# A change to a kernel

A Trainium2 kernel in raw Bass. Each change is traced through the code before it is run; then its result is given, and at the end why.

## The inputs

From the reference program:

~~~python
D_MODEL = 1024
BATCH = 1
SEQ = 512
DEPTH = 2
GRID_W = 64
EPS = 1e-6
Q_BLOCK = 128
ROPE_THETA = 10000.0
NEG_INF = -1e30
N_GROUPS = 4
GROUP_WIDTH = D_MODEL // N_GROUPS
MIX_WIDTH = N_GROUPS * GROUP_WIDTH
D_FF = 256 * ((8 * D_MODEL // 3 + 255) // 256)
NA_HEAD_DIM = 64
NA_HEADS = GROUP_WIDTH // NA_HEAD_DIM
NA_KH = 8
NA_KW = 16
MLA_HEADS = 4
MLA_V = GROUP_WIDTH // MLA_HEADS
MLA_NOPE = 64
MLA_ROPE = 32
MLA_Q_RANK = D_MODEL // 4
MLA_KV_RANK = D_MODEL // 8
DIFF_HEADS = 4
DIFF_V = GROUP_WIDTH // DIFF_HEADS
DIFF_QK = DIFF_V // 2
GQA_HEADS = 4
GQA_KV_HEADS = 2
GQA_DIM = GROUP_WIDTH // GQA_HEADS
T5_BUCKETS = 32
T5_MAX_DIST = 128
A_IN = 3 * NA_HEADS * NA_HEAD_DIM
B_IN = MLA_Q_RANK + MLA_KV_RANK + MLA_ROPE
C_IN = 3 * DIFF_HEADS * DIFF_V
D_IN = (GQA_HEADS + 2 * GQA_KV_HEADS) * GQA_DIM
IN_WIDTH = A_IN + B_IN + C_IN + D_IN
IN_SPLITS = [A_IN, A_IN + B_IN, A_IN + B_IN + C_IN]
DEPTH_2 = 1
D_MIX = D_MODEL
D_GROUP = D_MIX // 4
HEAD_DIM = 64
def setup_inputs(seed=0):
    out = dict(first_inputs(seed))
    for name, value in second_inputs(seed + 1).items():
        if name != "x":
            out[name + "_2"] = value
    return out
def setup_inputs(seed=0):
    import zlib
    import numpy as np
    out = dict(_drawn_inputs(seed))
    spreads = {}
    factors = {'na_q_norm': 2.801,
     'na_k_norm': 3.006,
     'mla_q_lat_norm': 3.06,
     'mla_q_norm': 3.273,
     'mla_k_norm': 2.911,
     'diff_q_norm': 3.804,
     'diff_k_norm': 3.815,
     'gqa_q_norm': 3.039,
     'b_forget_2': 46.28,
     'rwkv_w2_2': 8.0,
     'rwkv_a0_2': 4.501,
     'rwkv_a2_2': 4.441,
     'rwkv_ln_g_2': 5.867,
     'rwkv_ln_b_2': 8.0,
     'lru_conv_b_2': 4.053,
     'lru_b_a_2': 64.0,
     'lru_b_x_2': 50.524}
    for name, (base, spread) in spreads.items():
        noise = np.random.default_rng([zlib.crc32(name.encode()), seed]).standard_normal(out[name].shape)
        drawn = base * np.exp(spread * noise) if base else spread * noise
        out[name] = jnp.asarray(drawn.astype(out[name].dtype))
    for name, factor in factors.items():
        out[name] = (out[name] * factor).astype(out[name].dtype)
    return out
~~~

## The kernel

This version passes the check below. Parts that the changes do not touch are left out, as marked.

~~~python
from contextlib import ExitStack
import numpy as np
import concourse.bass as bass
from concourse import mybir
F32 = mybir.dt.float32
F32R = mybir.dt.float32r
ALU = mybir.AluOpType
ACT = mybir.ActivationFunctionType
AX = mybir.AxisListType
P = 128
D = 1024
S = 512
DEPTH = 2
GRID_W = 64
EPS = 1e-6
NEG = -1e30
G = D // 4
F = 256 * ((8 * D // 3 + 255) // 256)
KD = D // P
KF = F // P
T = S // P
HEADS = 4
HD = G // HEADS
NA_KH, NA_KW = 8, 16
# ... lines 25 to 45 left out
assert sum(w for _, w in IN_CHUNKS) == IN_W and G == PW == Q_RANK
# ... lines 47 to 68 left out
NA_M = 2 * NA_KH - 2
def attention_pairs():
    tiles = range(T)
# ... lines 72 to 77 left out
    rest, last = diff[2 * T:], list(mla)
# ... lines 79 to 103 left out
TURNS = ([("na", t, None) for t in range(T)] + [("lat", t, None) for t in range(T)] +
# ... lines 105 to 107 left out
TURNS.sort(key=lambda x: -1 if x[2] is None else x[2])
# ... lines 109 to 118 left out
def nth(step, first, every, n):
    k, rest = divmod(step - first, every)
# ... lines 121 to 126 left out
def turn_bank(n):
    kind, j, _ = TURNS[n]
# ... lines 129 to 131 left out
RW_LORA = 32
# ... lines 133 to 135 left out
FORGET = 4 * G
SB_AT = FORGET + HEADS
RW_AT = SB_AT + 4 * G
LORA_AT = RW_AT + 3 * G
RG_AT = LORA_AT + 2 * RW_LORA
# ... lines 141 to 155 stand in the diff
IN2_TOK = [m for m, x in enumerate(IN2_STEPS) if x[1] == "tok"]
IN2_FEAT = [m for m, x in enumerate(IN2_STEPS) if x[1] != "tok"]
# ... lines 158 to 163 stand in the diff
                  ("lru_conv_b_2", 2), ("lru_b_a_2", 2), ("lru_b_x_2", 2), ("lru_lambda_2", 2), ("b_forget_2", 1)):
    COLS2[_name] = sum(n for _, n in COLS2.values()), _n
N_COLS2 = sum(n for _, n in COLS2.values())
CHUNK = HD
N_CHUNK = S // CHUNK
LEVELS = 6
assert 1 << LEVELS == CHUNK
# ... lines 171 to 191 stand in the diff
def norm_at(l, j):
    return 1 + 3 * l + j
# ... lines 194 to 196 left out
def build_program(nc, A, out):
    ctx = ExitStack()
    with ctx:
# ... lines 200 to 206 left out
        def sem(name):
            return ctx.enter_context(nc.semaphore(name))
        xT = sb("xT", [P, KD, S])
        h_hi_at = place[0]
        h_hi = sb("h_hi", [P, KD, S], F32R)
        h_lo_at = place[0]
        h_lo = sb("h_lo", [P, KD, S], F32R)
        spare = sb("spare", [P, 4, S], F32, h_lo_at + 4 * (KD - 4) * S)
        wide_at = place[0]
        wide = sb("wide", [P, KF * S])
# ... lines 217 to 219 left out
        work = sb("work", [P, KF * S])
# ... lines 221 to 226 left out
        probs = sb("probs", [P, 2, S])
        probsT = sb("probsT", [P, 2, S])
# ... lines 229 to 262 left out
        mix_rows = mixed[:, :, :, :].rearrange("p a t n -> p (a t n)").rearrange("p (j s) -> p j s", j=4)
# ... lines 264 to 274 left out
        banks = ctx.enter_context(nc.psum_tensor("bank", [P, 8 * S], F32))
        bank = [banks[:, b * S:(b + 1) * S] for b in range(8)]
        def two_banks(b):
            return banks[:, b * S:(b + 2) * S].rearrange("p (j s) -> p j s", j=2)
        SCORE, TURNED, MIXED, MISC = 0, 2, 4, 6
# ... lines 280 to 374 left out
        t5_flat = t5_bias[:, :, :].rearrange("p h n -> p (h n)")
        na_flat = na_bias[:, :, :].rearrange("p h n -> p (h n)")
        def tiles(flat, j, n):
            return flat[:, j * S:(j + n) * S].rearrange("p (j s) -> p j s", j=n)
        def tokens(flat, j):
            return flat[:, j * S:(j + 2) * S].rearrange("p (t n) -> p t n", t=T)
        def small(name):
            a, n = SMALL[name]
            return na_flat[:, a:a + n]
        def col2(name, j=0, n=1, rows_=P):
            a = COLS2[name][0] + j
            return cols2[0:rows_, a:a + n]
        feat2 = tiles(wide, 0, KF)
        rw_raw = tiles(t5_flat, 0, 7)
        spare_hi = sb("spare_hi", [P, 4, S], F32, h_hi_at + 4 * 2 * S)
# ... lines 390 to 417 stand in the diff
        mix_flat = mixed[:, :, :, :].rearrange("p a t n -> p (a t n)")
# ... lines 419 to 426 left out
        small_loaded = sem("small_loaded")
        cols2_loaded = sem("cols2_loaded")
        in2_done = sem("in2_done")
        in2_tok = sem("in2_tok")
        in2_feat = sem("in2_feat")
        lru_hi = sem("lru_hi")
# ... lines 433 to 444 left out
        turn2 = sem("turn2")
        turn2_copied = sem("turn2_copied")
# ... lines 447 to 463 left out
        lru_done = sem("lru_done")
# ... lines 465 to 471 left out
        kk_root = sem("kk_root")
# ... lines 473 to 478 stand in the diff
        centred = sem("centred")
# ... lines 480 to 507 left out
        def parts(at, k, n, a=0):
# ... lines 509 to 624 left out
        def _(pe):
# ... lines 626 to 771 left out
            def attention(l):
                pe.wait_ge(proj_copied, at_layer(l, N_PROJ, N_PROJ))
                for step in range(N_STEPS):
# ... lines 775 to 786 left out
                    if 0 <= p < N_P:
                        single = PAIRS[p][0] == "diff"
                        if single:
                            pe.wait_ge(pair_ready, at_layer(l, len(DIFF), DIFF.index(p) + 1))
# ... lines 791 to 858 left out
            def project2():
# ... lines 860 to 865 stand in the diff
                        else:
                            pe.wait_ge(in2_feat, IN2_FEAT.index(m - 4) + 1)
# ... lines 868 to 871 left out
                    else:
                        last = product(bank[m % 4][:, :], w_parts(slot(DEPTH, n), KD, P if kind == "lora" else G,
                                                                  slice(t * P, (t + 1) * P)), h_parts(), KD, ready)
                    last.then_inc(in2_done, 1)
                    if m == 0:
# ... lines 877 to 882 stand in the diff
                        pe.wait_ge(turn2_copied, n - 2 - TURN2_RWKV + 1)
                    else:
                        m = n - 2 if n - 2 < TURN2_RWKV else n - 2 - 2 * T
                        pe.wait_ge(y_split, at_layer(DEPTH, 2 * len(MIXERS), m + 1))
                for j, part in enumerate(parts):
                    last = pe.transpose(bank[MISC + n % 2][:, j * P:(j + 1) * P], part, ident[:, :])
                last.then_inc(turn2, 1)
            def lru_gate_products(ct):
# ... lines 891 to 894 left out
                for g, name in enumerate(("w_a", "w_x")):
                    for par in range(2):
                        rows_ = slice(par * HD, (par + 1) * HD)
# ... lines 898 to 900 left out
            def rwkv_rates(ct):
# ... lines 902 to 907 left out
                for g in range(2):
                    rows_ = slice(g * RW_LORA, (g + 1) * RW_LORA)
# ... lines 910 to 912 left out
            def rwkv_key_sums():
                pe.wait_ge(kk_sq, 1)
                pe.wait_ge(rates_ready, 2)
# ... lines 916 to 931 stand in the diff
                    u = step
                    if u < N_FOX:
# ... lines 934 to 955 left out
                    if 0 <= u < N_FOX:
# ... lines 957 to 960 left out
                        for t in range(i + 1):
                            last = pe.matmul(bank[MIXED + u % 2][:, 0:P], probsT[:, u % 2, t * P:(t + 1) * P],
# ... lines 963 to 969 stand in the diff
                    if u < N_FOX:
# ... lines 971 to 975 left out
                        pe.matmul(bank[SCORE + u % 2][:, 0:n], feat2[b:b + HD, SQ_T + h // 2, i * P:(i + 1) * P],
                                  feat2[b:b + HD, SK_T + h // 2, 0:n], start=True, stop=True).then_inc(sb_scores, 1)
# ... lines 978 to 987 left out
                    if 0 <= u < N_FOX:
# ... lines 989 to 992 left out
                        else:
                            pe.wait_ge(fox_taken, N_FOX - 1 + u)
# ... lines 995 to 1004 left out
            def rwkv_turns(t):
                pe.wait_ge(rw_feats, 1)
# ... lines 1007 to 1027 stand in the diff
                        for half in range(2):
                            t0 = (2 * e + ci) * P + half * HD
                            cut, rows_ = slice(t0, t0 + HD), slice(half * HD, (half + 1) * HD)
                            for j, left in enumerate((rw_beta, rw_kappa)):
                                o = j * 2 * P + ci * P + pair * HD
                                for par in range(2):
                                    feat = slice(par * HD, (par + 1) * HD)
# ... lines 1035 to 1037 left out
            def halves(to, left, right):
                for z, unit in enumerate(UNITS):
                    for half in range(2):
                        rows_ = slice(half * HD, (half + 1) * HD)
                        last = pe.matmul(to[rows_, unit_cut(z)], left(rows_, z, *unit), right(rows_, z, *unit),
                                         start=True, stop=True)
                return last
            def rwkv_inverses():
# ... lines 1046 to 1052 stand in the diff
                    halves(bank[LEVEL_U[e]], lambda r, z, *_: level_T[r, e, unit_cut(z)], lambda r, *_: ident[r, r])\
                        .then_inc(level_u[e], 1)
                pe.wait_ge(centred, 1)
                pe.wait_ge(y_split, at_layer(DEPTH, 2 * len(MIXERS), 4))
                for e in range(2):
                    halves(bank[MISC + e],
                           lambda r, z, par, ci, pair: pairs_a[e][r, par, (4 + 2 * ci + pair) * HD:(5 + 2 * ci + pair) * HD],
                           lambda r, z, par, ci, pair: vc_tok[r, 2 * e + ci, unit_cut(2 * pair + par)]).then_inc(fromv_done, 1)
# ... lines 1061 to 1078 left out
                for e in range(2):
                    pe.wait_ge(inverse_ready[e], LEVELS)
                    for z, (par, ci, pair) in enumerate(UNITS):
                        for half in range(2):
                            rows_, o = slice(half * HD, (half + 1) * HD), unit_cut(2 * ci + pair)
# ... lines 1084 to 1088 left out
            def rwkv_out(c, h):
                e, ci, pair, par = c // 2, c % 2, h // 2, h % 2
                o, z = 2 * ci + pair, 4 * par + 2 * ci + pair
                sums = []
                for half in range(2):
                    rows_, g = slice(half * HD, (half + 1) * HD), 2 * c + half
# ... lines 1095 to 1106 left out
            def rwkv_states():
                for g in range(N_CHUNK):
                    c, half = divmod(g, 2)
                    e, ci = divmod(c, 2)
                    rows_ = slice(half * HD, (half + 1) * HD)
# ... lines 1112 to 1116 left out
                    if g:
                        pe.wait_ge(state_ready, g)
                        for par, pair, z, _ in units:
                            feat = slice(par * HD, (par + 1) * HD)
# ... lines 1121 to 1173 left out
        def _(act):
# ... lines 1175 to 1306 left out
            def turn_copy(l, n):
                kind, t, _ = TURNS[n]
                act.wait_ge(turned, at_layer(l, N_TURNED, n + 1))
                whole = bank[MISC + turn_bank(n)]
                if kind == "up":
                    a, w = ((MQ_AT, HEADS * QKD), (KV_AT, HEADS * P))[t % 2]
                    act.copy(proj[:, t // 2, a:a + w], whole[:, 0:w]).then_inc(up_copied, 1)
                    return
                b = whole[:, :].rearrange("p (j s) -> p j s", j=4)
                cut = slice(t * P, (t + 1) * P)
                if kind == "lat":
                    for j in range(2):
                        act.activation(lat_T[j][:, cut], b[:, j, :], ACT.Copy, scale=col("mla_q_lat_norm", j))
                    last = act.activation(lat_T[2][:, cut], b[:, 2, :], ACT.Copy, scale=col("mla_kv_lat_norm"))
                elif kind == "gqa":
                    last = act.copy(qk_T[:, GQ_T:GQ_T + 3, cut], b[:, 0:3, :])
                elif kind == "mla":
                    o = mk_tile(l) if t % 2 else MQ_T
                    last = act.copy(qk_T[0:QKD, o:o + HEADS, t // 2 * P:(t // 2 + 1) * P], b[0:QKD])
                else:
                    o = NA_T if kind == "na" else DF_T
                    act.activation(qk_T[:, o:o + 2, cut], b[:, 0:2, :], ACT.Copy, scale=col(kind + "_q_norm"))
                    last = act.activation(qk_T[:, o + 2:o + 4, cut], b[:, 2:4, :], ACT.Copy, scale=col(kind + "_k_norm"))
                last.then_inc(turn_copied, 1)
# ... lines 1331 to 1393 left out
            def forget_logs():
                act.wait_ge(forget_in, 1)
                act.activation(forget_abs, forget, ACT.Abs)
                act.drain()
                act.activation(forget_abs, forget_abs, ACT.Exp, scale=-1.0)
                act.drain()
                act.activation(forget_abs, forget_abs, ACT.Ln, bias=1.0).then_inc(forget_ln, 1)
            def project2():
                norm_root(norm_at(DEPTH - 1, NEXT_NORM), DEPTH - 1)
                act.wait_ge(diag_ready, spread_at(DEPTH - 1, NEXT_NORM) + 1)
                for m, (n, kind, at, t) in enumerate(IN2_STEPS):
                    act.wait_ge(in2_done, m + 1)
# ... lines 1406 to 1424 stand in the diff
                act.drain()
# ... lines 1426 to 1440 left out
            def lru_roots():
                act.wait_ge(lru_room, 1)
                for ct in range(2):
                    last = act.activation(lru_t[:, ct, :], lru_t[:, ct, :], ACT.Sqrt)
                last.then_inc(lru_root, 1)
# ... lines 1446 to 1452 stand in the diff
            def rwkv_sigmoids(ct):
# ... lines 1454 to 1457 left out
            def rwkv_key_root():
                act.wait_ge(kk_least, 1)
                inverse_root(rw_norm, rw_norm).then_inc(kk_root, 1)
            def rwkv_decays():
                act.wait_ge(decay_logs, 1)
# ... lines 1463 to 1478 stand in the diff
                    u = step
                    if u < N_FOX:
# ... lines 1481 to 1487 left out
                    if u >= 0:
                        n = (FOX_UNITS[u][1] + 1) * P
                        act.wait_ge(fox_turned, u + 1)
# ... lines 1491 to 1497 stand in the diff
                    if u < N_FOX:
# ... lines 1499 to 1509 left out
                    if 0 <= u < N_FOX:
# ... lines 1511 to 1514 left out
                        act.activation(probs[:, u % 2, 0:n], sb_rest[:, u % 2, 0:n], ACT.Exp).then_inc(sb_probs, 1)
                    u = step - 2
                    if u >= 0:
# ... lines 1518 to 1521 left out
                        act.copy(probsT[:, u % 2, 0:n], bank[TURNED + u % 2][:, 0:n]).then_inc(sb_T, 1)
                    beside_stick(step)
            def mixed_copies(m, k):
                for j in range(2):
                    act.wait_ge(turn2, m + j + 1)
                    act.copy(h_hi[:, k + j, :], bank[MISC + (m + j) % 2][:, :]).then_inc(y_hi_ready, 1)
            def beside_stick(step):
# ... lines 1529 to 1531 left out
                if t is not None:
                    for j, (x, y) in enumerate(((v_tok, alpha_tok), (beta_tok, kappa_tok))):
                        m = TURN2_RWKV + 2 * t + j
                        act.wait_ge(turn2, m + 1)
                        act.copy(x[:, t, :], bank[MISC + m % 2][:, 0:G])
                        act.copy(y[:, t, :], bank[MISC + m % 2][:, G:2 * G]).then_inc(turn2_copied, 1)
            def out_root(t):
                act.wait_ge(y_done, t + 1)
                act.activation(y_sq, bank[RW_Y[t % 2]][:, 0:G], ACT.Square).then_inc(yn_sq, 1)
                act.wait_ge(yn_mean, t + 1)
                inverse_root(gn_rs[:, t, :], gn_ms[:, t, :]).then_inc(yn_root, 1)
            def rwkv():
                for e in range(2):
                    act.wait_ge(fromv_done, e + 1)
                    act.copy(from_v[:, e, :], bank[MISC + e][:, :]).then_inc(fromv_ready, 1)
                for v in range(1, LEVELS):
                    for e in range(2):
                        act.wait_ge(level_u[e], v + 1)
                        act.copy(level_U[:, e, :], bank[LEVEL_U[e]][:, :]).then_inc(level_u_ready[e], 1)
# ... lines 1551 to 1558 left out
                    out_root(t)
# ... lines 1560 to 1567 stand in the diff
            mixed_copies(TURN2_STICK, 2)
            rwkv()
# ... lines 1570 to 1578 left out
        def _(dve):
# ... lines 1580 to 1598 left out
            def second_part(first, k, x):
                dve.wait_ge(h_hi_ready, first + k + 1)
                dve.tensor_tensor(h_lo[:, k, :], x, h_hi[:, k, :].bitcast(F32), ALU.subtract).then_inc(h_ready, 1)
# ... lines 1602 to 1617 left out
            def mean_of_squares(n):
                dve.wait_ge(ssq_ready, n + 1)
                dve.tensor_scalar(mean_sq[:, :], bank[MISC][:, 0:T], 1.0 / D, EPS, ALU.mult, ALU.add).then_inc(mean_ready, 1)
# ... lines 1621 to 1643 left out
            def norm_out(l):
                for k in range(KD):
                    last = dve.scalar_tensor_tensor(xT[:, k, :], xT[:, k, :], col("final_norm", k), rstd_in,
                                                    ALU.mult, ALU.mult)
                last.then_inc(x_ready, 1)
                dve.drain()
            def final_tile(k):
# ... lines 1651 to 1657 left out
                for j in (0, 1) if k == 1 else (k,):
                    dve.tensor_scalar(xT[:, j, :], xT[:, j, :], col2("final_g_2", j), None, ALU.mult).then_inc(y_scaled, 1)
# ... lines 1660 to 2046 left out
            for l in range(DEPTH):
# ... lines 2048 to 2050 left out
                attention(l)
                mix_out(l)
# ... lines 2053 to 2058 stand in the diff
                dve.drain()
                dve.tensor_tensor_scan(forget_cum, forget_abs, forget, 0.0, ALU.mult, ALU.add)
# ... lines 2061 to 2068 stand in the diff
                        scale = HD ** -0.5 if at in (FQ_T, SQ_T) else 1.0
                        last = dve.scalar_tensor_tensor(feat2[:, at + t, :], b[:, :], scale, rstd, ALU.mult, ALU.mult)
                    elif kind == "rw":
                        last = dve.tensor_tensor(rw_raw[:, at + t, :], b[:, :], rstd, ALU.mult)
                    elif kind == "lora":
                        n_ = 2 * RW_LORA
                        dve.tensor_tensor(rw_raw[0:n_, at, :], b[0:n_, :], rstd[0:n_, :], ALU.mult)
                        last = dve.tensor_tensor(forget, b[n_:n_ + HEADS, :], rstd[n_:n_ + HEADS, :], ALU.mult)
# ... lines 2077 to 2088 stand in the diff
                    dve.tensor_tensor(h_lo[:, k + j, :], bank[MISC + j][:, :], h_hi[:, k + j, :].bitcast(F32), ALU.subtract)\
                        .then_inc(y_split, 1)
            def forget_cum_sums():
                dve.memset(ones_wide, 1.0)
                dve.drain()
                dve.wait_ge(small_loaded, 16 * 9)
                for h in range(HEADS):
                    dve.tensor_scalar(cum_sel[:, h, :], forget_cum, ident[0:HEADS, h:h + 1], None, ALU.mult)
                    dve.tensor_scalar(cum_neg[:, h, :], forget_cum, ident[0:HEADS, h:h + 1], -1.0, ALU.mult, ALU.mult)\
                        .then_inc(cum_ready, 1)
            def lru_conv_of(ct):
                x, xc = feat2[:, LX_T + ct, :], lru_xc[:, ct, :]
                dve.tensor_scalar(xc, x, col2("lru_conv_w_2", (CONV_W - 1) * 2 + ct), col2("lru_conv_b_2", ct),
                                  ALU.mult, ALU.add)
                for back in range(1, CONV_W):
                    dve.drain()
                    dve.scalar_tensor_tensor(xc[:, back:], x[:, :S - back], col2("lru_conv_w_2", (CONV_W - 1 - back) * 2 + ct),
                                             xc[:, back:], ALU.mult, ALU.add)
                if ct:
                    dve.drain()
                    dve.nop().then_inc(lru_conv, 1)
                    dve.tensor_copy(lru_sp[:, 0:2], col2("lru_lambda_2", 0, 2)).then_inc(lru_lam, 1)
# ... lines 2111 to 2131 left out
            def lru_scan():
# ... lines 2133 to 2136 left out
                for ct in range(2):
                    dve.tensor_tensor_scan(lru_e[:, ct, :], lru_a[:, ct, :], lru_i[:, ct, :], 0.0, ALU.mult, ALU.add)
# ... lines 2139 to 2157 stand in the diff
            def rwkv_key_squares():
                for ct in range(2):
                    dve.tensor_scalar(rw_kk[:, ct, :], rw_k[:, ct, :], col2("rwkv_k_k_2", ct), None, ALU.mult)
                dve.drain()
                dve.tensor_tensor(rw_norm, rw_kk, rw_kk, ALU.mult).then_inc(kk_sq, 1)
            def rwkv_key_least():
                dve.wait_ge(kk_ss, 1)
                for ct in range(2):
                    last = dve.tensor_scalar(rw_norm[:, ct, :], bank[MISC + ct][:, :], 1e-12, None, ALU.max)
# ... lines 2167 to 2172 stand in the diff
                    dve.tensor_tensor_scan(rw_cum[:, ct, :], small("chunk_keep"), rw_ld[:, ct, :], 0.0, ALU.mult, ALU.add)
                dve.drain()
                dve.tensor_tensor(rw_prev, rw_cum, rw_ld, ALU.subtract)
                dve.drain()
                dve.nop().then_inc(decay_logs, 1)
            def rwkv_keys():
# ... lines 2179 to 2183 left out
            def rwkv_beta():
                dve.wait_ge(kk_root, 1)
                dve.tensor_tensor(rw_kk, rw_kk, rw_norm, ALU.mult)
# ... lines 2187 to 2219 stand in the diff
                    u = step
                    if u < N_FOX:
# ... lines 2222 to 2230 left out
                    if u >= 0:
                        h, i = FOX_UNITS[u]
                        dve.wait_ge(fox_probs, u + 1)
                        dve.reciprocal(share[:, u % 4:u % 4 + 1], total[:, u % 4:u % 4 + 1])
                        dve.drain()
# ... lines 2236 to 2242 stand in the diff
                mean = seg_ms[:, 0, 0:T * HEADS]
                dve.tensor_reduce(mean, v, AX.X, ALU.add)
# ... lines 2245 to 2247 left out
                dve.tensor_tensor(vc_tok.rearrange("p t (h n) -> p (t h) n", h=HEADS), v,
                                  mean.unsqueeze(2).to_broadcast([P, T * HEADS, HD]), ALU.subtract).then_inc(centred, 1)
            def gate(y, at):
                dve.drain()
                dve.wait_ge(in2_tok, len(IN2_TOK))
                dve.tensor_tensor(y, y, tok2[:, :, at:at + G], ALU.mult).then_inc(gated, 1)
            def stick():
                for step in range(N_FOX + 3):
                    u = step
                    if u < N_FOX:
# ... lines 2258 to 2260 left out
                        keep, rest, log = sb_keep[:, u % 2, :], sb_rest[:, u % 2, :], sb_log[:, u % 2, :]
# ... lines 2262 to 2273 left out
                        dve.tensor_tensor(rest[:, cut], rest[:, cut], small("strict_add"), ALU.add).then_inc(sb_logit, 1)
                    u = step - 3
                    if u >= 0:
                        h, i = FOX_UNITS[u]
                        dve.wait_ge(sb_mix, u + 1)
                        dve.tensor_copy(mixed[:, 1, i, h * HD:(h + 1) * HD], bank[MIXED + u % 2][:, h % 2 * HD:(h % 2 + 1) * HD])\
# ... lines 2280 to 2291 stand in the diff
                v, gate_ = v_tok[:, t, :], tok2[:, t, TOK_RG:TOK_RG + G]
# ... lines 2293 to 2295 left out
                    dve.tensor_tensor(v, v, small("ln_b"), ALU.add)
# ... lines 2297 to 2299 left out
                    dve.tensor_tensor(gate_, gate_, small("ln_g"), ALU.mult)
# ... lines 2301 to 2360 left out
            def rwkv_states():
                for g in range(N_CHUNK):
                    c, half = divmod(g, 2)
                    e, ci = divmod(c, 2)
                    rows_ = slice(half * HD, (half + 1) * HD)
# ... lines 2366 to 2404 left out
            dve.wait_ge(cols2_loaded, 16)
# ... lines 2406 to 2411 stand in the diff
            gate(mixed[:, 1], TOK_SG)
# ... lines 2413 to 2424 left out
def small_tables():
# ... lines 2426 to 2428 left out
    feat = np.arange(G)
# ... lines 2430 to 2503 left out
~~~

## The check

Each version is built for the chip and then run in the instruction-level simulator with its race detector on. The run must end, and the outputs must be finite and agree with the reference within bounds. A version can fail by a data race, a semaphore race, a deadlock, NaN or inf, wrong values, a read of memory that it has not written, or a refusal by the build. The simulator fills memory that was never written with NaN and refuses most reads of bytes that still belong to an earlier tile.

## Change 1, to the kernel above

~~~diff
--- before.py
+++ after.py
@@ -141,15 +141,15 @@
 LX_AT = RG_AT + G
 LG_AT = LX_AT + G
 IN2_W = LG_AT + G
-IN2_PANELS = ([[(a, G)] for a in (LG_AT, LX_AT, 3 * G, SB_AT + 3 * G, RG_AT)] + [[(a * G, G)] for a in range(3)] +
-              [[(SB_AT + a * G, G)] for a in range(3)] + [[(LORA_AT, 2 * RW_LORA), (FORGET, P - 2 * RW_LORA)]] +
-              [[(RW_AT + a * G, G)] for a in range(3)])
+IN2_PANELS = ([[(LX_AT, G)], [(LG_AT, G)], [(RW_AT, G)], [(RW_AT + G, G)],
+               [(LORA_AT, 2 * RW_LORA), (FORGET, P - 2 * RW_LORA)], [(RW_AT + 2 * G, G)]] +
+              [[(a, G)] for a in (0, G, SB_AT, SB_AT + G, 2 * G, 3 * G, SB_AT + 2 * G, SB_AT + 3 * G, RG_AT)])
 PAN2_OUT = len(IN2_PANELS)
 TOK_V, TOK_FG, TOK_SV, TOK_SG, TOK_RG = (j * G for j in range(5))
 FQ_T, FK_T, SQ_T, SK_T, LX_T, LG_T = 10, 12, 14, 16, 18, 20
-IN2_KINDS = [("feat", LG_T), ("feat", LX_T), ("tok", TOK_FG), ("tok", TOK_SG), ("tok", TOK_RG),
-             ("feat", FQ_T), ("feat", FK_T), ("tok", TOK_V), ("feat", SQ_T), ("feat", SK_T), ("tok", TOK_SV),
-             ("lora", 6), ("rw", 0), ("rw", 2), ("rw", 4)]
+IN2_KINDS = [("feat", LX_T), ("feat", LG_T), ("rw", 0), ("rw", 2), ("lora", 6), ("rw", 4),
+             ("feat", FQ_T), ("feat", FK_T), ("feat", SQ_T), ("feat", SK_T), ("tok", TOK_V), ("tok", TOK_FG),
+             ("tok", TOK_SV), ("tok", TOK_SG), ("tok", TOK_RG)]
 IN2_STEPS = [(n, kind, at, t) for n, (kind, at) in enumerate(IN2_KINDS)
              for t in range({"tok": T, "lora": 1}.get(kind, 2))]
 N_IN2 = len(IN2_STEPS)
@@ -158,6 +158,8 @@
 GATES_T = TOK_FG, TOK_SG, TOK_RG
 LAST_GATE = max(m for m, x in enumerate(IN2_STEPS) if x[1] == "tok" and x[2] in GATES_T)
 LORA_STEP = next(m for m, x in enumerate(IN2_STEPS) if x[1] == "lora")
+def in2_step(kind, at, t=1):
+    return next(m for m, x in enumerate(IN2_STEPS) if x[1:] == (kind, at, t))
 COLS2 = {}
 for _name, _n in (("final_g_2", KD), ("rwkv_mu_2", 7), ("rwkv_w0_2", 2), ("rwkv_a0_2", 2),
                   ("rwkv_k_k_2", 2), ("rwkv_k_a_2", 2), ("rwkv_r_k_2", 2), ("lru_conv_w_2", 2 * CONV_W),
@@ -171,21 +173,25 @@
 SMALL = {}
 for _name, _n in (("levels", LEVELS * CHUNK), ("strict_T", CHUNK), ("incl_T", CHUNK), ("eye", CHUNK), ("causal_add", P), ("strict_add", P),
                   ("strict_mul", P), ("head_ones", P), ("head_sel", 2 * HEADS), ("chunk_keep", S),
-                  ("ln_g", G), ("ln_b", G), ("lora_w", G), ("w_a", P), ("w_x", P)):
+                  ("ln_g", G), ("ln_b", G), ("lora_w", G), ("w_a", P), ("w_x", P), ("forget_cum", S)):
     SMALL[_name] = sum(n for _, n in SMALL.values()), _n
 N_SMALL_CONST = SMALL["ln_g"][0]
-assert sum(SMALL["w_x"]) <= HEADS * NA_M * GRID_W
+assert sum(SMALL["forget_cum"]) <= HEADS * NA_M * GRID_W
 FOX_UNITS = [(h, i) for h in range(HEADS) for i in range(T)]
 N_FOX = len(FOX_UNITS)
 TURN2_FOX, TURN2_RWKV = 0, 2
 TURN2_STICK = TURN2_RWKV + 2 * T
 TURN2_OUT = TURN2_STICK + 2
-BESIDE_STICK = {"fox": 1, "rwkv": 4, "bonus": 4 + 2 * T}
-BESIDE = {"conv": 0, "softplus": 2, "gates": (2, 4), "sigmoids": (3, 5), "shift": 2, "log_a": 6, "exps": 7, "room": 8,
-          "root": 9, "scan": 10, "lru_hi": 11, "lru_lo": 12,
-          "tanh": 6, "rates": (7, 9), "rate_sigmoids": (8, 10), "key_squares": 11, "key_sums": 12, "key_least": 13,
-          "key_root": 14, "decay_logs": 14, "decay_exps": 15, "key": 15, "beta": 16, "features": 17}
-assert BESIDE["features"] < N_FOX + 2
+BESIDE_STICK = {"fox": 1, "rwkv": 4, "centre": 5 + 2 * T}
+X_STEP, R_STEP, K_STEP, V_STEP = in2_step("feat", LX_T), in2_step("rw", 0), in2_step("rw", 2), in2_step("rw", 4)
+PE_BESIDE = {"gates": (R_STEP, R_STEP + 1), "rates": (V_STEP, V_STEP + 1), "key_sums": V_STEP + 2, "bonus": V_STEP + 9}
+ACT_BESIDE = {"softplus": X_STEP + 3, "sigmoids": (R_STEP, R_STEP + 1), "exps": LORA_STEP, "tanh": LORA_STEP + 1,
+              "root": V_STEP, "rate_sigmoids": (V_STEP, V_STEP + 1), "key_root": V_STEP + 3, "forget": V_STEP + 3,
+              "decay_exps": V_STEP + 4}
+DVE_BESIDE = {"conv": (X_STEP + 1, X_STEP + 2), "shift": {R_STEP: (0, 1), K_STEP: (2, 3), LORA_STEP: (6,), V_STEP: (4, 5)},
+              "log_a": K_STEP, "key_squares": LORA_STEP + 1, "room": LORA_STEP + 1, "scan": V_STEP + 1, "key_least": V_STEP + 2,
+              "decay_logs": V_STEP + 3, "forget": V_STEP + 4, "key": V_STEP + 4, "beta": V_STEP + 5, "bonus": V_STEP + 6,
+              "features": V_STEP + 7, "bonus_out": V_STEP + 10, "norm_out": in2_step("tok", TOK_FG)}
 def at_layer(l, per_layer, n):
     return l * per_layer + n
 MIX_NORM, FFN2_NORM, NEXT_NORM = 0, 1, 2
@@ -390,28 +396,29 @@
         spare_lo = sb("spare_lo", [P, 4, S], F32, h_lo_at + 4 * 2 * S)
         late_hi = sb("late_hi", [P, 2, S], F32, h_hi_at + 4 * 6 * S)
         cum_sel, cum_neg = spare_hi[0:HEADS], spare_lo[0:HEADS]
-        forget = work[0:HEADS, 18 * S:19 * S]
-        forget_abs = work[0:HEADS, 19 * S:20 * S]
-        forget_cum = work[0:HEADS, 20 * S:21 * S]
+        forget, forget_abs = mix_rows[0:HEADS, 0, :], mix_rows[0:HEADS, 1, :]
+        forget_cum = small("forget_cum")[0:HEADS]
         ones_wide = work[:, 6 * S:7 * S]
         sb_log, sb_keep, sb_rest = spare_hi[:, 0:2], spare_hi[:, 2:4], spare_lo[:, 0:2]
-        lru_xc, lru_r, lru_i = (tiles(work, 2 * j, 2) for j in range(3))
-        lru_a, lru_t, lru_e = tiles(work, 16, 2), tiles(work, 20, 2), lru_xc
+        lru_xc, lru_r, lru_a = tiles(wide, SQ_T, 2), tiles(wide, SK_T, 2), tiles(wide, FK_T, 2)
+        lru_i, lru_t, lru_e = tiles(wide, 0, 2), tiles(wide, 2, 2), lru_xc
+        lru_y = tiles(wide, LX_T, 2)
         lru_sp = lam
-        rw_mix = tiles(work, 7, 7)
-        rw_r, rw_k, rw_v, rw_lora = rw_mix[:, 0:2], rw_mix[:, 2:4], rw_mix[:, 4:6], rw_mix[:, 6, :]
-        rw_ld, rw_cum, rw_a, rw_kk = (tiles(work, 14 + 2 * j, 2) for j in range(4))
-        rw_inv, rw_prev, rw_dec = (tiles(work, 2 * j, 2) for j in range(3))
-        rw_alpha, rw_beta, rw_kappa = (tiles(t5_flat, 2 * j, 2) for j in range(3))
-        rw_norm = rw_kappa
-        rw_bonus, rw_key = rw_cum, rw_ld
-        rw_rho = [tiles(work, 18 + 2 * par, 2) for par in range(2)]
+        rw_r, rw_k, rw_v, rw_lora = rw_raw[:, 0:2], rw_raw[:, 2:4], rw_raw[:, 4:6], rw_raw[:, 6, :]
+        shifted = tiles(wide, FQ_T, 2)
+        rw_ld, rw_a, rw_kk = (tiles(work, 16 + 2 * j, 2) for j in range(3))
+        rw_cum, rw_prev = probs[:, :, :], probsT[:, :, :]
+        rw_norm, rw_inv, rw_dec = (tiles(wide, 4 + 2 * j, 2) for j in range(3))
+        rw_key = rw_kappa = rw_ld
+        rw_beta, rw_alpha = rw_a, rw_kk
+        rw_bonus = rw_norm
+        rw_rho = [rw_r, rw_k]
         tail = t5_flat[:, 6 * S:6 * S + 2 * N_CHUNK].rearrange("p (j g) -> p j g", j=2)
         bonus = t5_flat[:, 6 * S + 2 * N_CHUNK:6 * S + 2 * N_CHUNK + T * HEADS].rearrange("p (t h) -> p t h", t=T)
         alpha_tok, beta_tok, kappa_tok, y_tok = (tokens(work, j) for j in (4, 0, 9, 16))
         v_tok, vc_tok = tokens(wide, LX_T), tokens(wide, LG_T)
         pairs_a = [wide[:, (FQ_T + 2 * e) * S:(FQ_T + 2 * e + 2) * S].rearrange("p (a n) -> p a n", a=2) for e in range(2)]
-        pairs_r = [tiles(work, 2, 2), tiles(t5_flat, 0, 2)]
+        pairs_r = [tiles(work, 2, 2), tiles(work, 18, 2)]
         inverse, inverse_T = probs, probsT
         level_T, level_U = tiles(wide, SQ_T, 2), tiles(wide, SK_T, 2)
         from_v, w_T, u_tok, sa_tok = tiles(work, 6, 2), level_T, level_U, inverse
@@ -473,6 +480,7 @@
         decay_logs = sem("decay_logs")
         decay_exps = sem("decay_exps")
         rw_feats = sem("rw_feats")
+        bonus_ready = sem("bonus_ready")
         bonus_done = sem("bonus_done")
         bonus_taken = sem("bonus_taken")
         tok_copied = sem("tok_copied")
@@ -860,6 +868,8 @@
                 for m, (n, kind, at, t) in enumerate(IN2_STEPS):
                     if t == 0:
                         split(DEPTH, n)
+                    if m == PE_BESIDE["gates"][0]:
+                        pe.wait_ge(small_loaded, 16 * 9)
                     if m >= 4:
                         if m - 4 in IN2_TOK:
                             pe.wait_ge(in2_tok, IN2_TOK.index(m - 4) + 1)
@@ -877,6 +887,7 @@
                         sums_of_squares(norm_at(DEPTH - 1, NEXT_NORM), DEPTH - 1)
                     if m == 2:
                         spread_roots(spread_at(DEPTH - 1, NEXT_NORM), True)
+                    beside_project(m)
             def turn_tokens(n, parts):
                 if n >= 2:
                     if TURN2_RWKV <= n - 2 < TURN2_STICK:
@@ -916,16 +927,24 @@
                 for ct in range(2):
                     last = pe.matmul(bank[MISC + ct][:, :], small("head_ones"), rw_norm[:, ct, :], start=True, stop=True)
                 last.then_inc(kk_ss, 1)
-            def beside_fox(step):
+            def rwkv_bonus():
+                pe.wait_ge(bonus_ready, 1)
+                for t in range(T):
+                    for ct in range(2):
+                        last = pe.matmul(bank[MISC][:, t * HEADS:(t + 1) * HEADS], rw_bonus[:, ct, t * P:(t + 1) * P],
+                                         small("head_sel")[:, ct * HEADS:(ct + 1) * HEADS], start=(ct == 0), stop=(ct == 1))
+                last.then_inc(bonus_done, 1)
+            def beside_project(m):
                 for ct in range(2):
-                    if step == BESIDE["gates"][ct]:
+                    if m == PE_BESIDE["gates"][ct]:
                         lru_gate_products(ct)
-                    if step == BESIDE["rates"][ct]:
+                    if m == PE_BESIDE["rates"][ct]:
                         rwkv_rates(ct)
-                if step == BESIDE["key_sums"]:
+                if m == PE_BESIDE["key_sums"]:
                     rwkv_key_sums()
+                if m == PE_BESIDE["bonus"]:
+                    rwkv_bonus()
             def fox():
-                pe.wait_ge(small_loaded, 16 * 9)
                 pe.wait_ge(in2_tok, len(IN2_TOK))
                 pe.wait_ge(in2_feat, len(IN2_FEAT))
                 for step in range(N_FOX + 2):
@@ -963,7 +982,6 @@
                                              tok2[:, t, TOK_V + h // 2 * P:TOK_V + (h // 2 + 1) * P], start=(t == 0),
                                              stop=(t == i))
                         last.then_inc(fox_mix, 1)
-                    beside_fox(step)
             def stick():
                 for step in range(N_FOX + 3):
                     u = step
@@ -1007,21 +1025,12 @@
                 cut, m = slice(t * P, (t + 1) * P), TURN2_RWKV + 2 * t
                 turn_tokens(m, [rw_v[:, 0, cut], rw_v[:, 1, cut], rw_alpha[:, 0, cut], rw_alpha[:, 1, cut]])
                 turn_tokens(m + 1, [rw_beta[:, 0, cut], rw_beta[:, 1, cut], rw_kappa[:, 0, cut], rw_kappa[:, 1, cut]])
-            def rwkv_bonus():
-                pe.wait_ge(turn2_copied, 2 * T)
-                for t in range(T):
-                    for ct in range(2):
-                        last = pe.matmul(bank[MISC][:, t * HEADS:(t + 1) * HEADS], rw_bonus[:, ct, t * P:(t + 1) * P],
-                                         small("head_sel")[:, ct * HEADS:(ct + 1) * HEADS], start=(ct == 0), stop=(ct == 1))
-                last.then_inc(bonus_done, 1)
             def beside_stick(step):
                 if step == BESIDE_STICK["fox"]:
                     turn_mixed(0, TURN2_FOX)
                 t = nth(step, BESIDE_STICK["rwkv"], 2, T)
                 if t is not None:
                     rwkv_turns(t)
-                if step == BESIDE_STICK["bonus"]:
-                    rwkv_bonus()
             def rwkv_pairs(e, right, b):
                 for ci in range(2):
                     for pair in range(2):
@@ -1046,7 +1055,6 @@
                 pe.wait_ge(tok_copied, 1)
                 for e in range(2):
                     rwkv_pairs(e, (rw_alpha, rw_alpha), 2 * e)
-                pe.wait_ge(bonus_taken, 1)
                 turn_mixed(1, TURN2_STICK)
                 for e in range(2):
                     pe.wait_ge(level_ready[e], 1)
@@ -1406,19 +1414,16 @@
                     if kind == "tok":
                         act.activation(tok2[:, t, at:at + G], bank[m % 4][:, 0:G], ACT.Silu if at in GATES_T else ACT.Copy,
                                        scale=rstd_tok[:, t:t + 1]).then_inc(in2_tok, 1)
-                    if kind == "feat" and at == LX_T and t == 1:
-                        act.wait_ge(in2_feat, 2)
+                    if kind == "feat" and at == LG_T and t == 1:
+                        act.wait_ge(in2_feat, 4)
                         for ct in range(2):
                             last = act.activation(feat2[:, LG_T + ct, :], feat2[:, LG_T + ct, :], ACT.Silu)
                         last.then_inc(gates_ready, 1)
                     if m == LAST_GATE:
                         act.preload_act_table_set("natural_log_exp_and_others")
-                    if m == LORA_STEP + 1:
-                        forget_logs()
                     if (m + 1 == N_IN2 or IN2_STEPS[m + 1][0] != n) and n + 2 < len(IN2_PANELS):
                         split(DEPTH, n + 2, in2_width(n + 2))
-            def turn_copy(n):
-                act.wait_ge(turn2, n + 1)
+                    beside_project(m)
             def lru_softplus():
                 act.wait_ge(lru_lam, 1)
                 act.activation(lru_sp[:, 2:4], lru_sp[:, 0:2], ACT.Abs)
@@ -1446,7 +1451,7 @@
             def lru_first_parts():
                 for ct in range(2):
                     act.wait_ge(lru_done, ct + 1)
-                    act.copy(h_hi[:, 6 + ct, :], lru_a[:, ct, :]).then_inc(lru_hi, 1)
+                    act.copy(h_hi[:, 6 + ct, :], lru_y[:, ct, :]).then_inc(lru_hi, 1)
             def rwkv_tanh():
                 act.wait_ge(rw_mixed, 1)
                 act.activation(rw_lora[0:RW_LORA, :], rw_lora[0:RW_LORA, :], ACT.Tanh).then_inc(lora_tanh, 1)
@@ -1463,16 +1468,16 @@
                 act.activation(rw_dec[:, :, :], rw_cum[:, :, :], ACT.Exp)
                 act.activation(rw_inv[:, :, :], rw_cum[:, :, :], ACT.Exp, scale=-1.0)
                 act.activation(rw_prev[:, :, :], rw_prev[:, :, :], ACT.Exp).then_inc(decay_exps, 1)
-            def beside_fox(step):
+            def beside_project(m):
                 for name, run in (("softplus", lru_softplus), ("exps", lru_exponentials), ("root", lru_roots),
-                                  ("lru_hi", lru_first_parts), ("tanh", rwkv_tanh), ("key_root", rwkv_key_root),
+                                  ("tanh", rwkv_tanh), ("forget", forget_logs), ("key_root", rwkv_key_root),
                                   ("decay_exps", rwkv_decays)):
-                    if step == BESIDE[name]:
+                    if m == ACT_BESIDE[name]:
                         run()
                 for ct in range(2):
-                    if step == BESIDE["sigmoids"][ct]:
+                    if m == ACT_BESIDE["sigmoids"][ct]:
                         lru_sigmoids(ct)
-                    if step == BESIDE["rate_sigmoids"][ct]:
+                    if m == ACT_BESIDE["rate_sigmoids"][ct]:
                         rwkv_sigmoids(ct)
             def fox():
                 for step in range(N_FOX + 1):
@@ -1491,7 +1496,6 @@
                         if u >= 2:
                             act.wait_ge(fox_mix, u - 1)
                         act.copy(probsT[:, u % 2, 0:n], bank[TURNED + u % 2][:, 0:n]).then_inc(fox_T, 1)
-                    beside_fox(step)
             def stick():
                 for step in range(N_FOX + 2):
                     u = step
@@ -1560,8 +1564,8 @@
                 split(DEPTH, PAN2_OUT + 1, PAN)
             act.wait_ge(cols2_loaded, 16)
             project2()
+            lru_first_parts()
             fox()
-            act.preload_act_table_set("natural_log_exp_and_others")
             stick()
             act.drain()
             act.nop().then_inc(tok_copied, 1)
@@ -2053,6 +2057,7 @@
                 ffn(l, 2)
             def forget_sums():
                 dve.wait_ge(forget_ln, 1)
+                dve.wait_ge(small_loaded, 16 * 9)
                 dve.scalar_tensor_tensor(forget, forget, 0.0, forget_abs, ALU.min, ALU.subtract)
                 dve.drain()
                 dve.memset(forget_abs, 1.0)
@@ -2061,8 +2066,6 @@
             def project2():
                 for m, (n, kind, at, t) in enumerate(IN2_STEPS):
                     b = bank[m % 4]
-                    if m == 4:
-                        norm_out(DEPTH - 1)
                     if kind != "tok":
                         dve.wait_ge(in2_done, m + 1)
                     if kind == "feat":
@@ -2077,12 +2080,11 @@
                     if m == LORA_STEP + 1:
                         dve.drain()
                         dve.tensor_scalar(forget, forget, col2("b_forget_2", rows_=HEADS), None, ALU.add).then_inc(forget_in, 1)
-                    if m == LORA_STEP + 3:
-                        forget_sums()
                     if kind != "tok":
                         last.then_inc(in2_feat, 1)
                     if (m + 1 == N_IN2 or IN2_STEPS[m + 1][0] != n) and n + 2 < len(IN2_PANELS):
                         split(DEPTH, n + 2, KD * sum(w for _, w in IN2_PANELS[n + 2]))
+                    beside_project(m)
             def mixed_parts(m, k):
                 for j in range(2):
                     dve.wait_ge(y_hi_ready, at_layer(DEPTH, 2 * len(MIXERS), m + j + 1))
@@ -2139,19 +2141,19 @@
                 dve.drain()
                 dve.wait_ge(gates_ready, 1)
                 for ct in range(2):
-                    dve.tensor_tensor(lru_a[:, ct, :], lru_e[:, ct, :], feat2[:, LG_T + ct, :], ALU.mult).then_inc(lru_done, 1)
+                    dve.tensor_tensor(lru_y[:, ct, :], lru_e[:, ct, :], feat2[:, LG_T + ct, :], ALU.mult).then_inc(lru_done, 1)
             def lru_second_parts():
                 for ct in range(2):
                     dve.wait_ge(lru_hi, ct + 1)
-                    dve.tensor_tensor(h_lo[:, 6 + ct, :], lru_a[:, ct, :], h_hi[:, 6 + ct, :].bitcast(F32), ALU.subtract)
+                    dve.tensor_tensor(h_lo[:, 6 + ct, :], lru_y[:, ct, :], h_hi[:, 6 + ct, :].bitcast(F32), ALU.subtract)
                 dve.drain()
             def rwkv_shift(j):
                 n = P if j < 6 else 2 * RW_LORA
-                x, m = rw_raw[0:n, j, :], rw_mix[0:n, j, :]
+                x, m = rw_raw[0:n, j, :], shifted[0:n, j % 2, :]
                 dve.tensor_tensor(m[:, 1:], x[:, :S - 1], x[:, 1:], ALU.subtract)
                 dve.tensor_scalar(m[:, 0:1], x[:, 0:1], -1.0, None, ALU.mult)
                 dve.drain()
-                dve.scalar_tensor_tensor(m, m, col2("rwkv_mu_2", j, rows_=n), x, ALU.mult, ALU.add)
+                dve.scalar_tensor_tensor(x, m, col2("rwkv_mu_2", j, rows_=n), x, ALU.mult, ALU.add)
                 if j == 6:
                     dve.drain()
                     dve.nop().then_inc(rw_mixed, 1)
@@ -2167,6 +2169,7 @@
                 last.then_inc(kk_least, 1)
             def rwkv_decay_logs():
                 dve.wait_ge(rates_ready, 2)
+                dve.wait_ge(small_loaded, 16 * 9)
                 dve.tensor_scalar(rw_ld, rw_ld, -float(np.exp(-0.5)), None, ALU.mult)
                 dve.drain()
                 for ct in range(2):
@@ -2187,33 +2190,40 @@
                 dve.drain()
                 dve.tensor_tensor(rw_beta, rw_kk, rw_a, ALU.mult)
                 dve.drain()
+            def rwkv_bonus():
+                for ct in range(2):
+                    last = dve.scalar_tensor_tensor(rw_bonus[:, ct, :], rw_r[:, ct, :], col2("rwkv_r_k_2", ct), rw_key[:, ct, :],
+                                                    ALU.mult, ALU.mult)
+                last.then_inc(bonus_ready, 1)
             def rwkv_features():
                 dve.wait_ge(decay_exps, 1)
-                for ct in range(2):
-                    dve.scalar_tensor_tensor(rw_bonus[:, ct, :], rw_r[:, ct, :], col2("rwkv_r_k_2", ct), rw_key[:, ct, :],
-                                             ALU.mult, ALU.mult)
                 dve.tensor_tensor(rw_alpha, rw_kk, rw_prev, ALU.mult)
                 dve.tensor_tensor(rw_beta, rw_beta, rw_inv, ALU.mult)
+                dve.tensor_copy(tail, rw_dec[:, :, CHUNK - 1::CHUNK])
+                dve.drain()
                 dve.tensor_tensor(rw_kappa, rw_key, rw_inv, ALU.mult)
-                dve.tensor_copy(tail, rw_dec[:, :, CHUNK - 1::CHUNK])
-                dve.drain()
-                for par in range(2):
-                    feat, rest = (slice(z * HD, (z + 1) * HD) for z in (par, 1 - par))
-                    dve.tensor_tensor(rw_rho[par][feat], rw_r[feat], rw_dec[feat], ALU.mult)
-                    dve.memset(rw_rho[par][rest], 0.0)
+                dve.tensor_tensor(rw_rho[1][HD:P], rw_r[HD:P], rw_dec[HD:P], ALU.mult)
+                dve.memset(rw_rho[1][0:HD], 0.0)
+                dve.drain()
+                dve.tensor_tensor(rw_rho[0][0:HD], rw_r[0:HD], rw_dec[0:HD], ALU.mult)
+                dve.memset(rw_rho[0][HD:P], 0.0)
                 dve.drain()
                 dve.nop().then_inc(rw_feats, 1)
-            def beside_fox(step):
-                if step - BESIDE["conv"] in (0, 1):
-                    lru_conv_of(step - BESIDE["conv"])
-                if 0 <= step - BESIDE["shift"] < 4:
-                    for j in range(2 * (step - BESIDE["shift"]), min(7, 2 * (step - BESIDE["shift"]) + 2)):
-                        rwkv_shift(j)
+            def bonus_out():
+                dve.wait_ge(bonus_done, 1)
+                dve.tensor_copy(bonus, bank[MISC][:, 0:T * HEADS].rearrange("p (t h) -> p t h", t=T))\
+                    .then_inc(bonus_taken, 1)
+            def beside_project(m):
+                if m in DVE_BESIDE["conv"]:
+                    lru_conv_of(DVE_BESIDE["conv"].index(m))
+                for j in DVE_BESIDE["shift"].get(m, ()):
+                    rwkv_shift(j)
                 for name, run in (("log_a", lru_log_a), ("room", lru_input_room), ("scan", lru_scan),
-                                  ("lru_lo", lru_second_parts), ("key_squares", rwkv_key_squares),
-                                  ("key_least", rwkv_key_least), ("decay_logs", rwkv_decay_logs), ("key", rwkv_keys),
-                                  ("beta", rwkv_beta), ("features", rwkv_features)):
-                    if step == BESIDE[name]:
+                                  ("key_squares", rwkv_key_squares), ("key_least", rwkv_key_least),
+                                  ("decay_logs", rwkv_decay_logs), ("forget", forget_sums), ("key", rwkv_keys),
+                                  ("beta", rwkv_beta), ("bonus", rwkv_bonus), ("features", rwkv_features),
+                                  ("bonus_out", bonus_out), ("norm_out", lambda: norm_out(DEPTH - 1))):
+                    if m == DVE_BESIDE[name]:
                         run()
             def fox():
                 for step in range(N_FOX + 2):
@@ -2236,7 +2246,6 @@
                         dve.wait_ge(fox_mix, u + 1)
                         dve.tensor_scalar(mixed[:, 0, i, h * HD:(h + 1) * HD], bank[MIXED + u % 2][:, h % 2 * HD:(h % 2 + 1) * HD],
                                           share[:, u % 4:u % 4 + 1], None, ALU.mult).then_inc(fox_taken, 1)
-                    beside_fox(step)
             def centre_values():
                 dve.wait_ge(turn2_copied, 2 * T)
                 v = v_tok.rearrange("p t (h n) -> p (t h) n", h=HEADS)
@@ -2280,12 +2289,8 @@
                             .then_inc(sb_taken, 1)
                     if step == BESIDE_STICK["fox"] + 1:
                         mixed_parts(0, 0)
-                    if step == BESIDE_STICK["bonus"] + 2:
+                    if step == BESIDE_STICK["centre"]:
                         centre_values()
-                    if step == BESIDE_STICK["bonus"] + 1:
-                        dve.wait_ge(bonus_done, 1)
-                        dve.tensor_copy(bonus, bank[MISC][:, 0:T * HEADS].rearrange("p (t h) -> p t h", t=T))\
-                            .then_inc(bonus_taken, 1)
             def heads_of(x):
                 return x.rearrange("p (h n) -> p h n", h=HEADS)
             def out_room(t, half):
@@ -2406,6 +2411,7 @@
             norm_root(norm_at(DEPTH - 1, NEXT_NORM), spread_at(DEPTH - 1, NEXT_NORM), DEPTH - 1)
             project2()
             forget_cum_sums()
+            lru_second_parts()
             fox()
             gate(mixed[:, 0], TOK_FG)
             stick()
~~~

### Trace

1. Hunks in the diff's order.
 - `IN2_PANELS`/`IN2_KINDS`: reordered, with all `tok` panels last.
 - `in2_step` added; `SMALL` gains `forget_cum`; `BESIDE` is split into `PE_BESIDE`, `ACT_BESIDE` and `DVE_BESIDE`, keyed by projection step.
 - Buffers: `forget*` move to `mix_rows` and `small`; the LRU and RWKV temporaries move to `wide`, `probs`, `probsT`, `rw_raw` and `work` 16 to 21; `pairs_r[1]` moves to `work` 18.
 - New semaphore `bonus_ready`.
 - PE: `small_loaded` wait moved; `beside_project(m)` added; `rwkv_bonus` moved out of stick; the `bonus_taken` wait removed.
 - ACT: gate Silu at `LG_T` with `in2_feat` 4; `forget_logs` moved; `lru_first_parts` placed after `project2`; one table preload and an unused `turn_copy` header removed.
 - DVE: `norm_out` and `forget_sums` moved; shifts done in place; `lru_y` added; `rwkv_features` reordered; `bonus_out` added; `lru_second_parts` placed after `forget_cum_sums`.

2. Step numbers. LX is m = 0,1; LG 2,3; rw0 4,5; rw2 6,7; lora 8; rw4 9,10; FQ 11,12; FK 13,14; SQ 15,16; SK 17,18; TOK_V 19-22; FG 23-26; SV 27-30; SG 31-34; RG 35-38. `N_IN2` = 39. So X_STEP = 1, R_STEP = 5, K_STEP = 7, LORA_STEP = 8, V_STEP = 10. PE: gates 5,6; rates 10,11; key sums 12; bonus 19. DVE: conv 2,3; scan 11; beta 15; bonus 16; features 17; bonus_out 20; norm_out 24. The gate Silu at m = 3 needs four `in2_feat` increments, and DVE supplies them at m = 0..3.

3. `SMALL` space: 384+64+64+64+128+128+128+128+8+512+256+256+256+128+128 = 2632 columns, plus 512 = 3144. The assert allows 4*14*64 = 3584. The new name fits, and `N_SMALL_CONST` stays at the start of `ln_g`. `forget_cum` is first written by the scan, after `small_loaded`.

4. Do early temporaries in `wide` 0..9 meet the `tok2` writes? The `tok2` declaration is left out; five 256-column parts times four tokens is 5120 columns, which fits tiles 0..9 below `FQ_T`. On that layout `rw_bonus` is columns 2048..3071, and TOK_V with t = 2 lands at 2560..2815 on ACT at m = 21. ACT waits for `in2_done` 22. PE issues the bonus matmuls after m = 19, before m = 21, and the Trainium skill (TensorE) states that matmuls complete in program order. For t = 3 the write lands at 3840..4095, in `rw_inv`. PE m = 22 waits for DVE's m = 18 `in2_feat`, which follows features at m = 17 and its drains. Those overlaps are ordered.

5. Bonus in bank MISC: PE waits `bonus_ready`, issued at DVE m = 16, after `key_least` read the banks at m = 12. `bonus_out` copies at m = 20, before DVE reaches fox and gates `mixed`. The later turn through MISC comes after that gating, so the removed `bonus_taken` wait is not missed on the printed path.

6. Aliases. `rw_rho = [rw_r, rw_k]`: `rw_k` is used by `rwkv_keys` at m = 14 and is overwritten at m = 17. `rw_rho[1]` reads `rw_r[HD:P]` before the memset of `rw_rho[0][HD:P]`, with a drain between. `rw_kappa = rw_ld = rw_key` is rewritten elementwise, after the bonus read. `pairs_r[1]` on `rw_beta` depends on product lines left out.

7. Same-engine reads: does `rwkv_shift(0)` at m = 5 see `rw_raw[:, 0]` from m = 4, and `rwkv_shift(6)` at m = 8 see its own step's write? Only `split` lies between the write and the shift, and its DVE body is left out. The conv at m = 2 depends likewise on the split at the end of m = 1. This stays undecided.

8. The end of DVE's `project2`. The only printed wait on the projection is:
 `if kind != "tok": dve.wait_ge(in2_done, m + 1)`.
 Before the change the final kind was `("rw", 4)`, so DVE left the loop only after `in2_done` 39 and every projection matmul was complete. After the change the last such wait is m = 18, value 19. Steps 19..38 are `tok`, where DVE has only splits, `bonus_out` (`bonus_done`, from PE at m = 19) and `norm_out`.

9. Can a split hold DVE long enough? A split is called only when `n + 2 < 15`, so the last is at n = 12, m = 30, for panel 14. Panel 14 is PE's m = 35..38, and PE calls `split(DEPTH, n)` at t = 0, taking that panel's ready parts. The split must therefore come before those products and cannot wait for them. At m = 31..38 DVE has no split and no `DVE_BESIDE` entry.

10. What follows is `forget_cum_sums()`: a memset of `ones_wide`, a drain, `dve.wait_ge(small_loaded, 16 * 9)`, then for h = 0..3 writes of `cum_sel[:, h, :]` and `cum_neg[:, h, :]`. The `small_loaded` count was already reached at DVE m = 13 in `rwkv_decay_logs`. `cum_sel` is `spare_hi[0:HEADS]`, at `h_hi_at + 4 * 2 * S`: `h_hi` tiles 2..5, partitions 0..3. `cum_neg` is the same region of `h_lo`.

11. Who reads those bytes? The projection product takes `h_parts(), KD`, the activations split into `h_hi` and `h_lo` over all eight tiles. For m = 35..38 PE reads tiles 2..5 of both. No increment by those matmuls is waited on by DVE before the `cum_sel` writes. The engines are ordered only by semaphores, so this write against read is unordered, and RG's products can also pick up forget sums.

12. Does the added LRU tail cover it? `lru_second_parts` waits `lru_hi`, which ACT issues after `in2_done` 39, but it runs after `forget_cum_sums`. ACT's own writes of `h_hi` 6,7 are ordered by that wait. The wait arrives too late for `cum_sel` and `cum_neg`.

13. Forecast. The undecided `split` drains and left-out alias lines are only possible faults. The lost `in2_done` wait is visible: DVE writes `h_hi`/`h_lo` tiles 2..5 while PE has up to eight tok products outstanding, and nothing orders them. Changed values could follow, but the race detector should meet the unordered access first.

Verdict before the run: it fails with a data race (chance of passing: 6 in 100).

### Result

The version failed with a data race.

~~~text
RaceCondition: Single-core race (core 0)
READ(wide_53) without proper synchronization with prior op WRITE(wide_53) which is DVE instruction #1754, but this READ is only synchronized with DVE instructions through #1753.
Prior Instruction I-15949 : DVE TensorScalarPtr wait:S[in2_done]>=1 out=[dt.float32@wide_53_set+9216:[[11264, 128], [1, 512]]] in=[dt.float32@bank_set:[[4096, 128], [1, 512]], 1, dt.float32@mixed_62_set+1536:[[2048, 128], [1, 512]]] op0=AluOpType.mult reverse0=False op1=AluOpType.mult reverse1=False apply_transpose=False is_tensor_scalar_addr=False is_scalar_tensor_tensor=True is_tensor_tensor_scan=False negate_second_output=False  update:S[in2_feat]++1
Current Instruction I-15956 : DVE TensorScalarPtr out=[dt.float32@wide_53_set+7168:[[11264, 128], [1, 512]]] in=[dt.float32@wide_53_set+9216:[[11264, 128], [1, 512]], dt.float32@cols2_91_set+31:[[42, 128], [1, 1]], dt.float32@cols2_91_set+33:[[42, 128], [1, 1]]] op0=AluOpType.mult reverse0=False op1=AluOpType.add reverse1=False apply_transpose=False is_tensor_scalar_addr=False is_scalar_tensor_tensor=False is_tensor_tensor_scan=False negate_second_output=False 
~~~

## Trying a fix

Step 7's conv doubt: offset 9216 is tile 18, `LX_T`, written at m = 0; offset 7168 is tile 14, `lru_xc`, in `lru_conv_of(0)`. No DVE drain separates them. One drain opening `beside_project` serves conv and shifts; steps 8 to 12 still need `in2_done` at `N_IN2`.

~~~diff
--- before.py
+++ after.py
@@ -2092,4 +2092,5 @@
                         .then_inc(y_split, 1)
             def forget_cum_sums():
+                dve.wait_ge(in2_done, N_IN2)
                 dve.memset(ones_wide, 1.0)
                 dve.drain()
@@ -2215,4 +2216,5 @@
                     .then_inc(bonus_taken, 1)
             def beside_project(m):
+                dve.drain()
                 if m in DVE_BESIDE["conv"]:
                     lru_conv_of(DVE_BESIDE["conv"].index(m))
~~~

The drain completes each projection write before a conv or shift reads it, and covers handovers between steps. The wait for 39 `in2_done` increments puts `ones_wide`, `cum_sel` and `cum_neg` after every projection product; PE reaches 39 without needing forget sums, so no cycle arises. Left-out bodies and the reused `wide` and `work` tiles could still hide another race, which keeps the chance short of certain. Chance of passing: 74 in 100.

The patched version passed the check.

The run confirms that both added lines together leave no fault the check sees, though the patched version was not run on a chip. The drain cures the reported pair. Neither hunk was tested alone. The drain runs at all 39 steps, though `DVE_BESIDE` names work at only 16. The wait keeps `forget_cum_sums` behind the last token products, as the last wait of the loop did before the change. Neither undoes the move.

## Why change 1 failed

The rule comes from the message: DVE program order alone does not order a read after a write. Before the change the convolution ran at fox step 0. After the LX writes (m = 2, 3 there) `norm_out(DEPTH - 1)` ran at m = 4 and ended in `dve.drain()`, which stood between them. The Trainium skill (PSUM) says a drain waits for the engine to go idle.

On a chip the harm is unclear: the Trainium skill (VectorE) measured stale same-engine reads between consecutive ops and says one intervening DVE op removes them, and here the m = 1 and m = 2 writes intervene. Not run on a chip.

The trace in hindsight. The outcome was forecast rightly, but by another cause than the reported one. Step 13 ranked the `in2_done` pair first: "the race detector should meet the unordered access first". It also called the drains "only possible faults", where the message shows a fault. Step 7 had named this very read, "The conv at m = 2", and left it undecided because the body of `split` is left out; the result settles that this split does not order it. Step 7's "Only `split` lies between the write and the shift" is inexact for `rwkv_shift(0)`: the m = 5 projection write lies there too. Steps 8 to 12 describe a second fault, argued without the left-out bodies of `split` and `h_parts`, which no run showed; the patched version orders that pair with `dve.wait_ge(in2_done, N_IN2)` at the head of `forget_cum_sums`. Step 4 rests on a guessed `tok2` layout, and step 6 leaves `pairs_r[1]` open.

To carry over. When work on one engine, or a drain in its stream, is moved, look for a drain, or a semaphore wait that covers the write, between each same-engine write and its read. Look too for waits that vanish when the loop's last steps change kind.
